# A change to a kernel

A Trainium2 kernel in raw Bass. Each change is traced through the code before it is run; then its result is given, and at the end why.

## The inputs

From the reference program:

~~~python
D_MODEL = 1024
BATCH = 1
SEQ = 512
DEPTH = 2
GRID_W = 64
CTX_LEN = 256
HEAD_DIM = 64
N_HEADS_A = 8
N_KV_A = 2
N_HEADS_B = 8
N_KV_B = 2
BRANCH_WIDTH = 512
CONV_K = 3
WINDOW = 128
Q_BLOCK = 128
N_BRANCH = 3
N_EXPERTS = 16
EXPERT_HIDDEN = 1024
CAPACITY_FACTOR = 2
ROPE_BASE = 10000.0
EPS = 1e-6
NEG_INF = -1e30
KV_A = N_KV_A * HEAD_DIM
KV_B = N_KV_B * HEAD_DIM
KV_END = 2 * KV_A + 2 * KV_B
OFF_QA = KV_END
OFF_QB = OFF_QA + N_HEADS_A * HEAD_DIM
OFF_CONV = OFF_QB + N_HEADS_B * HEAD_DIM
OFF_GATE = OFF_CONV + 3 * BRANCH_WIDTH
PROJ_WIDTH = OFF_GATE + N_BRANCH * D_MODEL
DEPTH_2 = 1
A_HEADS = D_MODEL // (2 * HEAD_DIM)
A_KV_HEADS = max(1, A_HEADS // 4)
A_WINDOW = 128
B_HEADS = D_MODEL // (2 * HEAD_DIM)
B_PATTERNS = ((128, 1), (512, 4), (2048, 16))
BLOCK = 128
ROPE_THETA = 10000.0
NEG = -1e30
A_WIDTH = A_HEADS * HEAD_DIM
A_KV_WIDTH = A_KV_HEADS * HEAD_DIM
B_WIDTH = B_HEADS * HEAD_DIM
MIX_WIDTH = A_WIDTH + B_WIDTH
IN_WIDTH = sum(IN_SPLITS)
def setup_inputs(seed=0):
    out = dict(first_inputs(seed))
    for name, value in second_inputs(seed + 1).items():
        if name != "x":
            out[name + "_2"] = value
    return out
def setup_inputs(seed=0):
    import zlib
    import numpy as np
    out = dict(_drawn_inputs(seed))
    spreads = {}
    factors = {'ctx': 3.119,
     'g_mix': 4.549,
     'g_ffn': 5.887,
     'qg_a': 8.0,
     'kg_a': 8.0,
     'qg_b': 8.0,
     'kg_b': 8.0,
     'sink_b': 8.0,
     'norm_gain_2': 2.706,
     'q_norm_a_2': 8.0,
     'k_norm_a_2': 8.0,
     'sinks_a_2': 8.0,
     'q_norm_b_2': 8.0,
     'k_norm_b_2': 8.0}
    for name, (base, spread) in spreads.items():
        noise = np.random.default_rng([zlib.crc32(name.encode()), seed]).standard_normal(out[name].shape)
        drawn = base * np.exp(spread * noise) if base else spread * noise
        out[name] = __import__('jax').numpy.asarray(drawn.astype(out[name].dtype))
    for name, factor in factors.items():
        out[name] = (out[name] * factor).astype(out[name].dtype)
    return out
~~~

## The kernel

This version passes the check below. Parts that the changes do not touch are left out, as marked.

~~~python
from contextlib import ExitStack
import numpy as np
import concourse.bass as bass
from concourse import mybir
F32 = mybir.dt.float32
ALU = mybir.AluOpType
ACT = mybir.ActivationFunctionType
AX = mybir.AxisListType
P = 128
D = 1024
KD = D // P
NX, NC = 512, 256
NT = NX + NC
DEPTH = 2
HD = 64
HEADS = 8
EPS = 1e-6
E = 16
# ... lines 19 to 72 left out
class Count:
    def __init__(self, sem, keys):
        self.sem, self.at = sem, {k: n + 1 for n, k in enumerate(keys)}
        assert len(self.at) == len(keys)
def program(nc, x, c, ctx_in, c_ctx, w_ada, b_ada, g_mix, g_ffn, w_in, qg_a, kg_a, qg_b, kg_b, sink_b, conv_w,
            w_branch, w_out, w_router, w_e_gate, w_e_up, w_e_down, norm_gain_2, w_in_2, q_norm_a_2, k_norm_a_2,
            sinks_a_2, q_norm_b_2, k_norm_b_2, w_out_2, consts, out):
    with ExitStack() as stack:
        def sb(name, shape):
            return stack.enter_context(nc.sbuf_tensor(name, shape, F32))
        def sem(name):
            return stack.enter_context(nc.semaphore(name))
        ps = stack.enter_context(nc.psum_tensor("ps", [P, 8 * 512], F32))
        ring = sb("ring", [P, RING, 8 * CH])
        xT = sb("xT", [P, KD, NT])
        hT = sb("hT", [P, KD * NT])
# ... lines 89 to 92 left out
        vbuf = sb("vbuf", [P, 2560])
# ... lines 94 to 105 left out
        sq = sb("sq", [P, NT])
        rs = sb("rs", [P, NT])
        pr = sb("prob", [P, 4, NT])
# ... lines 109 to 112 left out
        rden = sb("rden", [P, HEADS])
        lsum = sb("lsum", [P, 2, HEADS])
        sdif = sb("sdif", [P, HEADS])
        sexp = sb("sexp", [P, HEADS])
        route = sb("route", [P, 12 * E + QUAD])
        ident = con[:, C_ID:C_ID + P]
        prob, probT = pr[:, 0:2, :], pr[:, 2:4, :]
        cond = pr[0:2 * KD, 2, 0:P]
# ... lines 121 to 126 stand in the diff
        rden_t = rs[:, 0:4 * P].rearrange("p (k t) -> p k t", k=4)
        turned = [b[:].rearrange("p (b k a g t) -> p b k a g t", b=2, k=6, a=2, g=2) for b in (merged, hT)]
        h3 = hT[:].rearrange("p (k t) -> p k t", k=KD)
        m3 = merged[:].rearrange("p (k t) -> p k t", k=KD)
        tok = merged[:].rearrange("p (t d) -> p t d", t=6)
        q3 = qbuf[:].rearrange("p (k t) -> p k t", k=4)
        o4 = obuf[:].rearrange("p (b k t) -> p b k t", b=2, k=4)
# ... lines 134 to 140 left out
        sg2 = merged[:, 0:8 * NX].rearrange("p (k t) -> p k t", k=8)
        o2 = obuf[:, 0:8 * NX].rearrange("p (k t) -> p k t", k=8)
# ... lines 143 to 165 left out
        brep = pr[:, 3, 320:320 + 6 * E].rearrange("p (t e) -> p t e", t=6)
        rtok = lsum[:, 0, :]
        s_cond = sem("cond_loaded")
        s_ident, s_const, s_param, s_x, s_rope2, s_router, s_out = (sem(n) for n in (
# ... lines 170 to 177 stand in the diff
        s_phase = sem("phase_done")
        slot_free = sem("slot_found_free")
        TBANK = [2048, 2560]
        BANK = [0, 1024, 2048, 3072, 3584]
# ... lines 182 to 187 stand in the diff
            for st, i in streams:
                q0, mask = (i * P if st == "x" else NX + i * P), None
                if st == "c":
                    segs, lo, hi, tiles = [(0, NC, NX)], 0, NC, [4, 5]
                elif br == 0:
                    segs, lo, hi, tiles = [(0, NX, 0), (NX, NC, NX)], 0, NT, list(range(6))
                elif i == 0:
                    segs, lo, hi, tiles, mask = [(512, 2 * P, 0), (768, NC, NX)], 512, 1024, [0, 1, 4, 5], 3 * P
                else:
                    n = min(3, NX // P + 1 - i)
                    segs, lo, hi, mask = [(256, NC, NX), (512, n * P, (i - 1) * P)], 256, 512 + n * P, 0
# ... lines 199 to 203 left out
        def units_second(br):
            units = []
            for i in range(NX // P):
                a = max(0, i - 1) if br == 0 else 0
                n = (i - a + 1) * P
                for g in range(4):
                    heads = (g, 4 + g) if br == 0 else (2 * g, 2 * g + 1)
                    units.append(dict(br=br, q0=i * P, t=i, g=g, heads=heads, kj=0 if br == 0 else g, segs=[(0, n, a * P)],
                                      lo=0, hi=n, tiles=list(range(a, i + 1)),
                                      mask=M_BAND + 2 * P - n if br == 0 else M_DIL + 4 * P - n,
                                      vcols=(0, HD) if br == 0 else (P + heads[0] * HD, P + heads[1] * HD)))
            return units
        UNITS = {l: units_first(l, 0) + units_first(l, 1) for l in range(DEPTH)}
# ... lines 217 to 230 stand in the diff
                    order.append(("T", l, s - 1, 0))
                if s < n:
                    order.append(("E", l, s))
                    if s % 4 == 3 and (l, units[s]["br"]) in SINK:
                        order.append(("K", l, s // 4))
                if banks > 1:
                    order.append(("T", l, s - 1, 1))
                if s % 4 == 1 and s >= 5:
                    order.append(("R", l, s // 4 - 1))
                if s >= 3:
                    h, part = (s - 3) // 2, (s - 3) % 2
                    if h < n // 2:
                        order.append(("V", l, h, part))
                        if part and h % 2:
# ... lines 245 to 250 stand in the diff
            for j in jobs:
                order.append(j)
                if len(rots) > 1:
                    order.append(rots.pop(0))
                if sums:
                    t = sums.pop(0)
                    order.append(("hs",) + t)
# ... lines 258 to 264 left out
        def with_modulation(l, jobs):
# ... lines 266 to 270 left out
            order = []
            for j in jobs:
                order.append(j)
                if todo:
                    order.append(todo.pop(0))
            assert not todo
            return order
# ... lines 278 to 284 stand in the diff
                dense += [("wout", l, d), ("lg", l, d - 1)]
            dense.append(("lg", l, KD - 1))
            return pipelined(first) + attention_order(l) + with_modulation(l, dense)
# ... lines 288 to 294 stand in the diff
        FIRST = [("adf", 0, 1, q) for q in range(4)] + [("ns", 0), ("adft", 0, 1)]
        FIRST += [("adf", 0, 0, q) for q in range(4)] + [("adft", 0, 0), ("pv", 1)]
        every = FIRST + [j for n in range(3) for j in PLAN[n]]
        def of(*kinds):
            return [j for j in every if j[0] in kinds]
        def event(name, keys):
            return Count(sem(name), keys)
# ... lines 302 to 311 left out
        xT_ready, first_added = event("x_turned", list(range(1, KD, 2))), sem("first_squares_added")
# ... lines 313 to 320 left out
        cg_ready = event("conv_gate_copied", of("conv_c"))
        cu_used = event("conv_input_used", of("conv_x"))
# ... lines 323 to 327 left out
        rc_ready = event("row_sum_inverted", of("Q"))
        bank_jobs = [of("T", "R")[r::2] for r in range(2)]
        bank_of = {j: r for r in range(2) for j in bank_jobs[r]}
        tb_full = [event(f"turned_full{r}", bank_jobs[r]) for r in range(2)]
        tb_done = [event(f"turned_copied{r}", bank_jobs[r]) for r in range(2)]
        pv_done = event("values_summed", of("V"))
        oT_ready = event("outT_ready", of("O"))
        sig_ready = event("gate_sigmoid", of("gate", "silg"))
        gate_used = event("gate_used", of("branch", "silg"))
# ... lines 337 to 339 left out
        sil_sig = sem("cond_sigmoid")
        sil_ready = sem("cond_ready")
# ... lines 342 to 346 left out
        sel_ready, gT_ready, xs_ready = sem("selection_ready"), sem("gatesT_ready"), sem("expert_in_ready")
        hT_ready = sem("hidden_turned")
        eg_sig, hm_ready, y_ready = sem("expert_gate_sigmoid"), sem("expert_hidden"), sem("expert_out_copied")
# ... lines 350 to 356 stand in the diff
                    [("eg", 0), ("eu", 0), ("eg", 1), ("eu", 1), ("in", 0), ("ed", 0), ("in", 1), ("in", 2), ("ed", 1),
                     ("in", 3), ("out", 0), ("out", 1), ("out", 2), ("out", 3)]]
        PARTS = {"eg": 4, "eu": 4, "ed": 4, "in": 1, "out": 1}
# ... lines 360 to 383 left out
        chunk_end = []
# ... lines 385 to 395 left out
        def ring3(s, k=8):
            return ring[:, s, :].rearrange("p (k f) -> p k f", k=k)
# ... lines 398 to 407 left out
        ROUND = [[(w, half, kk, pair) for w, half in WEIGHT_ORDER[0] for kk in range(4) for pair in range(2)],
# ... lines 409 to 416 left out
        def expert_loads(l, i, r):
            if l == 0:
                w, half, kk, pair = ROUND[0][r]
# ... lines 420 to 424 left out
        def chunk_of(j):
            kind, l, t = j[0], j[1], j[2]
            if kind == "qk":
                n = int(t[2:] or 0)
                if t[0] == "k" and l < 2:
                    return ("kv", l, "ab".index(t[1])), 0
                if l < 2:
                    return (t[:2], l, n // 2), n % 2
                return ("k2a", 0) if t == "ka" else ({"qa": "q2a", "kb": "k2b", "qb": "q2b"}[t[:2]], n // 2), n % 2
            if kind == "v":
                return ((("kv", l, t), 1) if l < 2 else (("k2a", 0), 1) if t == 0 else (("v2b", t - 1), 0))
            if kind[:4] == "conv":
                return (kind, l, t // 2), t % 2
            if kind == "gate":
# ... lines 439 to 444 stand in the diff
        def chunk_dmas(key):
            name, l = key[0], key[1]
            if len(key) == 2:
# ... lines 448 to 462 left out
            if name[:4] == "conv":
                return plain(wi, OFF_CONV + {"b": 0, "c": 512, "x": 1024}[name[5]] + n * CH)
            if name == "branch":
                if key[2] < 2:
                    return by_heads(w_branch[l, key[2]], n * CH, CH, 8)
                return [((slice(None), 8, slice(0, 4), slice(0, CH)), cols(w_branch[l, key[2]], n * CH, CH))]
# ... lines 469 to 475 stand in the diff
            return [chunk_of(j)[0]] if j[0] in WEIGHTED else []
        LOOPC = {}
        for n, jobs in enumerate((FIRST + PLAN[0], PLAN[1], PLAN[2])):
# ... lines 479 to 511 left out
        def width(l, name):
            return NT if l == 0 or (l == 1 and name in ("ka", "kb")) else NX
        def halves(w):
            return [(0, 512)] + ([(512, w)] if w > 512 else [])
# ... lines 516 to 532 left out
        def last_rot(l, br):
            return ("rot", l, "qb3" if br else "qa3")
        def scored(p, a, u):
            return pr[:, 2 * (p % 2) + a, 0:u["hi"] - u["lo"]]
        def stats(tile, t, u, a):
            c = 2 * u["g"] + a
# ... lines 539 to 548 stand in the diff
            return ("v", l, 2 if (l, br) == (2, 1) else br)
        def first_of_branch(l, p):
            return p % (len(UNITS[l]) // 2) == 0
        o_number = {j[1:]: n for n, j in enumerate(of("O"))}
        of_pair = {}
        for j in of("T"):
            of_pair.setdefault(j[1:3], []).append(j)
        @block.tensor
        def _(pe):
# ... lines 558 to 564 left out
            def begin(key, slot=None):
                if slot is None:
                    slot, turn[0] = turn[0], (turn[0] + 1) % 3
                if slot == 2 and in_banks[0]:
                    for r in range(2):
                        pe.wait_ge(tb_done[r].sem, bank_at[r])
                    in_banks[0] = False
                n = used[slot]
                used[slot] += 1
                job[key] = [slot, n, None]
                if n:
                    pe.wait_ge(free[slot], n)
                return BANK[slot]
            def part(mm, key):
                slot = job[key][0]
                parts[slot] += 1
                mm.then_inc(full[slot], 1)
                job[key][2] = parts[slot]
            def begin_bank(j):
                r = bank_of[j]
                if not in_banks[0]:
                    pe.wait_ge(free[2], used[2])
                    in_banks[0] = True
                if bank_at[r]:
                    pe.wait_ge(tb_done[r].sem, bank_at[r])
                bank_at[r] += 1
                return TBANK[r]
            def weights(key):
                n = chunk_key[key]
                slot, value = chunk_at[n]
                pe.wait_ge(w_full[slot], value)
                return n, slot
            def need(ev, key):
                pe.wait_ge(ev.sem, ev.at[key])
# ... lines 599 to 609 left out
            def product(key, ph, lhs, rhs, w, nk):
                b = begin(key)
                for a, e in halves(w):
                    for k in range(nk):
                        if ph is not None and (ph, k, a) not in seen_h:
                            need(h_ready, ph + (k, a))
                            seen_h.add((ph, k, a))
                        mm = pe.matmul(ps[:, b + a:b + e], lhs[:, k, :], rhs[:, k, a:e], start=k == 0, stop=k == nk - 1)
# ... lines 618 to 624 stand in the diff
                    wd = width(l, j[2] if kind == "qk" else "")
                    if kind == "branch":
                        br, d = j[2], j[3]
                        if d == 0 and br == 2:
                            need(oc_ready, ("conv_b", l, 3))
                        elif d == 0:
                            need(oT_ready, ("O", l, TILES[l] * (br + 1) - 1))
                        product(j, None, w, q3 if br == 2 else o4[:, br], wd, 4)
                    elif kind == "wout":
                        if j[2] == 0 and l < 2:
                            need(gate_used, ("branch", l, 1, KD - 1))
                        elif j[2] == 0:
                            need(oT_ready, ("O", 2, 2 * TILES[2] - 1))
                        product(j, None, w, m3 if l < 2 else o2, wd, KD)
                    else:
                        product(j, (l, "mix"), w, h3, wd, KD)
                    chunk_end[cn] = (full[job[j][0]], job[j][2])
                elif kind == "v":
                    ck, m = chunk_of(j)
                    cn, slot = weights(ck)
                    n, nt = (P, 6) if l < 2 else (P, 4) if j[2] == 0 else (CH, 4)
                    b = begin(j)
# ... lines 647 to 652 left out
                elif kind == "adf":
# ... lines 654 to 658 left out
                    cn, slot = weights(j)
# ... lines 660 to 684 left out
                elif kind == "acc":
                    chunk_end[chunk_key[j]] = (acc_used.sem, acc_used.at[j])
# ... lines 687 to 703 left out
                elif kind == "rb":
# ... lines 705 to 709 left out
                    part(mm, j)
                elif kind == "rr":
                    need(diag_ready, ("rb", l))
                    b = begin(j)
                    for w in range(2):
                        mm = pe.matmul(ps[:, b + w * E:b + (w + 1) * E], ones[0:E, :], diag[:, w, :], start=True, stop=True)
                    part(mm, j)
# ... lines 717 to 722 stand in the diff
                    b = BANK[HEAD_SUMS]
                    for w, (a, e) in enumerate(halves(width(l, ""))):
                        mm = pe.matmul(ps[0:E, b + a:b + e], wrs[:, w, d, :], xT[:, d, a:e], start=d == 0, stop=d == KD - 1)
                    if d == KD - 1:
                        part(mm, ("lg", l))
# ... lines 728 to 754 left out
                elif kind == "T":
# ... lines 756 to 763 left out
                    mm.then_inc(tb_full[bank_of[j]].sem, 1)
                elif kind == "R":
                    need(rc_ready, ("Q",) + j[1:])
                    b = begin_bank(j)
                    for g in range(4):
                        mm = pe.transpose(ps[:, b + g * P:b + (g + 1) * P], sq[:, g * P:(g + 1) * P], ident)
                    mm.then_inc(tb_full[bank_of[j]].sem, 1)
                elif kind == "V":
                    h, late = j[2:]
                    u = UNITS[l][2 * h]
                    v = attn_bufs(l, u["br"])[2]
                    if first_of_branch(l, 2 * h) and not late:
                        need(v_ready, last_v(l, u["br"]))
                        pe.wait_ge(free[HEAD_SUMS], used[HEAD_SUMS])
                    n = o_number[l, h // 2]
                    if not late:
                        for r in range(2):
# ... lines 781 to 790 stand in the diff
                    for g, m, a in steps[cut:] if late else steps[:cut]:
                        r = slice(a * HD, (a + 1) * HD)
                        if own:
                            out_, exp_, col = ps[r, b + g * P:b + (g + 1) * P], exps[:, m, a, g, :], UNITS[l][2 * h + g]["vcols"][a]
                        else:
                            out_, exp_, col = ps[r, b:b + 2 * P], exps[:, m, a].rearrange("p g t -> p (g t)"), u["vcols"][a]
                        mm = pe.matmul(out_, v(tiles[m], col), exp_, start=m == 0, stop=m == len(tiles) - 1,
                                       tile_position=(0, a * HD))
                    mm.then_inc(pv_done.sem, 1)
            def experts(l):
# ... lines 801 to 848 left out
                with pe.Fori(0, ROUNDS) as i:
                    def take(key):
                        t, n, per, _, _ = loop_job[l, key]
                        pe.wait_ge(set_free[t], i * per + n)
# ... lines 853 to 855 left out
                    def experts_product(key, lhs):
                        w, half = key
# ... lines 858 to 897 left out
                    def turn_hidden(n):
                        half = n // 2
                        pe.wait_ge(hm_ready, i * 2 + (1 + half + half_base))
# ... lines 901 to 1043 left out
        def _(pool):
# ... lines 1045 to 1060 left out
            for t in range(NX // P):
                pool.wait_ge(out_copied.sem, out_copied.at[t])
                pool.dma_start(out[0, t * P:(t + 1) * P, :], tok[:, t, :]).then_inc(s_out, 16)
            pool.wait_ge(s_out, 16 * (NX // P))
        class Engine:
            def __init__(self, eng, step_sem):
                self.eng, self.step, self.n, self.phases = eng, step_sem, 0, 0
            def do(self, ins, ev=None, key=None):
                if ev is None:
                    self.n += 1
                    ins.then_inc(self.step, 1)
                    self.eng.wait_ge(self.step, self.n)
                else:
                    ins.then_inc(ev.sem, 1)
                    self.eng.wait_ge(ev.sem, ev.at[key])
            def need(self, ev, key):
                self.eng.wait_ge(ev.sem, ev.at[key])
            def read(self, key):
                slot, _, value = job[key]
                self.eng.wait_ge(full[slot], value)
                return BANK[slot]
            def release(self, key):
                self.eng.sem_inc(free[job[key][0]], 1)
# ... lines 1084 to 1088 left out
        def _(act):
            A = Engine(act, act_step)
            sc = nc.scalar
            def func(o, i, f, **kw):
                return sc.activation(o, i, f, **kw)
            load_params(act, 0)
            b = A.read(("cond", 0))
            func(tmpc[:, :], ps[:, b:b + 2 * KD], ACT.Sigmoid).then_inc(sil_sig, 1)
# ... lines 1097 to 1110 left out
            def norm(ph, w):
# ... lines 1112 to 1120 left out
                for a, e in halves(w):
                    for d in range(KD):
                        A.need(hpre, ph + (d, a))
                        shift = zero3[:, d, 0:1] if l == 2 else mod3[:, l, SH1 + d, a // 512:a // 512 + 1]
                        A.do(func(h3[:, d, a:e], h3[:, d, a:e], ACT.Identity, bias=shift,
                                  scale=amp4[:, l, 0, d, a // 512:a // 512 + 1]), h_ready, ph + (d, a))
            group_turned = []
            def run(j):
# ... lines 1129 to 1150 left out
                elif kind == "hs":
# ... lines 1152 to 1156 left out
                    root(roots[n % 2], j, width(*j[1:]), HD)
                elif kind == "v":
                    b = A.read(j)
                    if l < 2:
                        A.do(sc.copy(v4[:, j[2]], ps[:, b:b + NT].rearrange("p (t f) -> p t f", f=P)), v_ready, j)
                    else:
                        n, f0 = (P, 0) if j[2] == 0 else (CH, P + CH * (j[2] - 1))
# ... lines 1164 to 1174 stand in the diff
                    A.need(xw_ready, ("wout",) + j[1:])
                    A.do(func(h3[:, j[2], 0:w], xT[:, j[2], 0:w], ACT.Square), sq_ready, ("n", l, "ffn", j[2]))
                elif kind in ("gate", "silg"):
                    w = width(l, "")
                    n = j[3] if kind == "gate" else j[2]
                    b = A.read(j)
                    if kind == "gate" and n >= 2:
                        A.need(gate_used, ("branch", l, j[2], n - 2))
# ... lines 1183 to 1190 stand in the diff
                    u = UNITS[j[1]][j[2]]
                    for a in range(2):
                        A.need(s_ready, ("S",) + j[1:] + (a,))
                        A.do(func(scored(j[2], a, u), scored(j[2], a, u), ACT.Exp, bias=stats(nms, j[2] // 4, u, a), scale=-1.0,
# ... lines 1195 to 1198 left out
                elif kind == "T" and j[3] % 2 == 0:
                    r = bank_of[j]
                    A.need(tb_full[r], j)
                    if j[2] >= 4:
                        A.need(pv_done, ("V", j[1], j[2] // 2 - 2, 1))
                    A.do(sc.copy(*turned_to(j)), tb_done[r], j)
                elif kind == "R" and l < 2:
                    r = bank_of[j]
                    A.need(tb_full[r], j)
                    if j[2] > 0:
                        A.need(oT_ready, ("O", j[1], j[2] - 1))
                    A.do(sc.copy(rden_t, ps[:, TBANK[r]:TBANK[r] + 512].rearrange("p (k t) -> p k t", k=4)), tb_done[r], j)
                elif kind == "O":
                    last_rs[0] = (oT_ready, j)
            def experts(l):
                w = width(l, "")
                b = A.read(("lg", l))
                A.do(sc.copy(lgT[:, 0:w], ps[0:E, b:b + w]), lgT_ready, l)
                A.release(("lg", l))
                b = A.read(("ss", l))
                sums = ps[:, b:b + 2 * (w // P)].rearrange("p (t z) -> p t z", z=2)[:, :, 0]
# ... lines 1220 to 1231 left out
                def gathered(b, n, before):
                    m = 0
                    for d in (2 * n, 2 * n + 1):
                        for w_, (a, e) in enumerate(((0, 2 * P), (2 * P, 3 * P))[:groups - 1]):
                            o = b + d % 2 * 512
                            func(xs3[:, d, a:e], ps[:, o + a:o + e], ACT.Identity, bias=mod3[:, l, SH2 + d, w_:w_ + 1],
                                 scale=amp4[:, l, 1, d, w_:w_ + 1]).then_inc(xs_ready, 1)
# ... lines 1239 to 1245 left out
                with act.Fori(0, ROUNDS) as i:
                    def read(key):
                        t, _, _, f, per = loop_job[l, key]
                        act.wait_ge(set_full[t], i * per + f)
# ... lines 1250 to 1252 left out
                    def sigmoid(half):
                        b = read(("eg", half))
                        func(hid[:, half, 0:groups, :], ps[:, b:b + groups * 512].rearrange("p (g f) -> p g f", g=groups),
                             ACT.Sigmoid).then_inc(eg_sig, 1)
                        act.wait_ge(eg_sig, i * 2 + (1 + half + half_base))
                    def turned(n):
# ... lines 1259 to 1269 left out
                    def output_pair(pair):
                        b = read(("ed", pair))
                        sc.copy(ye[:, pair, :], ps[:, b:b + D]).then_inc(y_ready, 1)
# ... lines 1273 to 1278 left out
                    def output(half):
# ... lines 1280 to 1282 left out
                        act.wait_ge(y_ready, i * 2 + (1 + half + half_base))
# ... lines 1284 to 1295 left out
                    if l == 0:
                        b = read(("gt", 1))
                        sc.copy(gTc, ps[:, b:b + NC]).then_inc(gT_ready, 1)
# ... lines 1299 to 1340 left out
        def _(dve):
# ... lines 1342 to 1357 left out
            v.tensor_tensor(silc[:, :, 1], tmpc[:, KD:2 * KD], ps[:, b + KD:b + 2 * KD], ALU.mult).then_inc(sil_ready, 1)
# ... lines 1359 to 1375 left out
            def accumulate(j):
# ... lines 1377 to 1381 left out
                for k in range(2):
                    weight = ring3(slot, 2)[:, k, :]
                    for w in range(2):
                        s = silc[:, 2 * q + k, w:w + 1]
                        if q == 0 and k == 0:
                            ins = v.tensor_scalar(macc[:, w, :], weight, s, None, ALU.mult)
                        else:
                            ins = v.scalar_tensor_tensor(macc[:, w, :], weight, s, macc[:, w, :], ALU.mult, ALU.add)
# ... lines 1390 to 1393 left out
            def modulation_group(j):
# ... lines 1395 to 1397 left out
                for w in range(2):
                    ins = v.tensor_tensor(mod3[:, l, 8 * g:8 * (g + 1), w].rearrange("p (r h) -> p r h", h=2),
# ... lines 1400 to 1410 left out
            def modulation_first(j):
                g = j[2]
                b = V.read(j)
                for h in range(2):
                    bias = pv[:, 0, PB_ADA + 8 * g + h:PB_ADA + 8 * (g + 1):2].unsqueeze(2).broadcast_to([P, 4, 2])
                    ins = v.tensor_tensor(mod3[:, 0, 8 * g + h:8 * (g + 1):2, :],
# ... lines 1417 to 1434 left out
            def run(j):
# ... lines 1436 to 1467 left out
                elif kind == "rot":
# ... lines 1469 to 1471 left out
                    b = V.read(j)
                    V.do(v.tensor_tensor(turn_term, ps[:, b:b + NX], con[:, C_SIN:C_SIN + NX], ALU.mult))
                    V.release(j)
# ... lines 1475 to 1495 stand in the diff
                    V.do(v.tensor_tensor(y[:, 0:w], y[:, 0:w], ps[:, b:b + w], ALU.mult), oc_ready, j)
                    V.release(j)
                elif kind == "branch":
                    br, d = j[2], j[3]
                    g = probT[:, d % 2, 0:w]
                    V.need(sig_ready, ("gate", l, br, d))
                    b = V.read(j)
                    if br == 2:
                        V.do(v.tensor_tensor(m3[:, d, 0:w], g, ps[:, b:b + w], ALU.mult), gate_used, j)
                        V.release(j)
                    else:
                        V.do(v.tensor_tensor(g, g, ps[:, b:b + w], ALU.mult))
                        V.release(j)
# ... lines 1509 to 1518 stand in the diff
                    for n in range(2):
                        ins = v.tensor_tensor(wrs[:, n], wr[:, :, :], amp4[:, l, 1, :, n].unsqueeze(2).broadcast_to([P, KD, E]), ALU.mult)
                        if n:
                            V.do(ins, rw_ready, j)
                        else:
                            V.do(ins)
# ... lines 1525 to 1535 left out
                elif kind == "lg" and j[2]:
                    d = j[2]
                    V.need(sq_ready, ("n", l, "ffn", d))
                    ins = v.tensor_tensor(h3[:, 0, 0:w], h3[:, 0, 0:w], h3[:, d, 0:w], ALU.add)
# ... lines 1540 to 1543 left out
                elif kind == "wout":
                    d = j[2]
                    b = V.read(j)
                    for a, e in halves(w):
                        if l < 2:
                            ins = v.scalar_tensor_tensor(xT[:, d, a:e], ps[:, b + a:b + e],
# ... lines 1550 to 1558 left out
                elif kind == "S":
# ... lines 1560 to 1572 left out
                        V.do(v.tensor_tensor_reduce(scored(j[2], a, u), ps[:, b + u["lo"]:b + u["hi"]], mask, -SCALE, least,
                                                    ALU.add, ALU.min, stats(nms, t, u, a)), s_ready, j + (a,))
                        V.release(j + (a,))
                    if j[2] % 4 == 3 and (l, u["br"]) in SINK:
                        sink = by_pair(sinks[:, SINK[l, u["br"]], :])
                        V.do(v.tensor_tensor(sinkd[:, t % 2, :].rearrange("p (g a) -> p g a", a=2), sink,
                                             nms[:, t % 2, :].rearrange("p (g a) -> p g a", a=2), ALU.add), sd_ready, ("K", j[1], t))
                elif kind == "Q":
                    t = j[2]
                    V.need(p_ready, ("E", l, 4 * t + 3, 1))
                    if (l, t // TILES[l]) in SINK:
                        V.need(sx_ready, ("K", l, t))
                        V.do(v.tensor_tensor(lsum[:, t % 2, :], lsum[:, t % 2, :], sinke[:, t % 2, :], ALU.add))
# ... lines 1586 to 1593 stand in the diff
                    if j[2] >= 4:
                        V.need(pv_done, ("V", j[1], j[2] // 2 - 2, 1))
                    V.do(v.tensor_copy(*turned_to(j)), tb_done[r], j)
                elif kind == "R" and l == 2:
                    r = bank_of[j]
                    br, t = divmod(j[2], TILES[2])
                    sg = sg2[:, 4 * br:4 * br + 4, t * P:(t + 1) * P]
                    V.need(tb_full[r], j)
                    V.do(v.tensor_tensor(sg, sg, ps[:, TBANK[r]:TBANK[r] + 512].rearrange("p (k t) -> p k t", k=4), ALU.mult),
                         tb_done[r], j)
# ... lines 1604 to 1610 stand in the diff
                        V.need(tb_done[bank_of["R", l, j[2]]], ("R", l, j[2]))
                        V.do(v.tensor_tensor(o4[:, br, :, tt], rden_t, sums, ALU.mult), oT_ready, j)
                    else:
                        V.do(v.tensor_tensor(o2[:, 4 * br:4 * br + 4, tt], sg2[:, 4 * br:4 * br + 4, tt], sums, ALU.mult), oT_ready, j)
            def experts(l):
                w = width(l, "")
                segs = halves(w)
                nt = w // P
                gates = gates3[:, 0:nt, :]
                def of_token(stat):
                    return stat[:, 0:nt].unsqueeze(2).broadcast_to([P, nt, E])
# ... lines 1622 to 1654 left out
                def four_of(n, t0, tiles, e0):
                    lo = (6 * n + t0) * E
                    return bass.AP(route[:, :].tensor, e0 + lo, [[12 * E + QUAD, P], [E, tiles], [1, QUAD]])
                def select(e0, before):
                    n = 0
                    for tiles, t0, cap, sel, gsel in ((4, 0, CX, selx, gselx), (2, 4, CC, selc, gselc))[:2 - l]:
# ... lines 1661 to 1663 left out
                        slot, gate = (four_of(n_, t0, tiles, e0).unsqueeze(3).broadcast_to(shape) for n_ in range(2))
# ... lines 1665 to 1667 left out
                        v.tensor_tensor(g4, s4, gate, ALU.mult).then_inc(sel_ready, 1)
# ... lines 1669 to 1674 left out
                with dve.Fori(0, ROUNDS) as i:
                    count = [0]
                    def step(ins):
                        count[0] += 1
                        ins.then_inc(dve_step, 1)
                        dve.wait_ge(dve_step, i * per_round + (V.n + count[0]))
                    def read(key):
                        t, _, _, f, per = loop_job[l, key]
                        dve.wait_ge(set_full[t], i * per + f)
# ... lines 1684 to 1689 left out
                    def hidden(half):
                        g = hid[:, half, 0:groups, :]
                        dve.wait_ge(eg_sig, i * 2 + (1 + half + half_base))
                        step(v.tensor_tensor(g, g, banks(("eg", half)), ALU.mult))
                        release(("eg", half))
                        v.tensor_tensor(g, g, banks(("eu", half)), ALU.mult).then_inc(hm_ready, 1)
                        dve.wait_ge(hm_ready, i * 2 + (1 + half + half_base))
# ... lines 1697 to 1730 left out
def kernel(**inputs):
# ... lines 1732 to 1735 left out
    for name in _INS + ["consts"]:
        a = constants() if name == "consts" else np.ascontiguousarray(inputs[name])
        arrays[f"in_{name}"] = a
        args.append(nc.dram_tensor(f"in_{name}", a.shape, mybir.dt.from_np(a.dtype), kind="ExternalInput").ap())
    args.append(nc.dram_tensor("out_x", (1, NX, D), F32, kind="ExternalOutput").ap())
    program(nc, *args)
    return run_bass_kernel_spmd(nc, [arrays], core_ids=[0]).results[0]["out_x"]
~~~

## The check

Each version is built for the chip and then run in the instruction-level simulator with its race detector on. The run must end, and the outputs must be finite and agree with the reference within bounds. A version can fail by a data race, a semaphore race, a deadlock, NaN or inf, wrong values, a read of memory that it has not written, or a refusal by the build. The simulator fills memory that was never written with NaN and refuses most reads of bytes that still belong to an earlier tile.

## Change 1, to the kernel above

~~~diff
--- before.py
+++ after.py
@@ -121,6 +121,9 @@
         roots = [rs, pr[:, 1, :]]
         squares = [sq, pr[:, 2, :]]
         turn_term = pr[:, 0, 0:NX]
+        conv_u = vbuf[:, 2 * D - NX:2 * D + NC]
+        turned_band = hT[:].rearrange("p (k t) -> p k t", k=KD)[:, :, NX:NT].rearrange(
+            "p (b k a) (g t) -> p b k a g t", b=2, k=2, g=2)
         mrow = [sq[:, n * CH:(n + 1) * CH] for n in (1, 2)]
         mrow2 = sq[:, CH:3 * CH].rearrange("p (w f) -> p w f", w=2)
         macc = vbuf[:, 0:2 * D].rearrange("p (w f) -> p w f", w=2)
@@ -170,8 +173,8 @@
             "ident_loaded", "const_loaded", "param_loaded0", "x_loaded", "rope2_loaded", "router_loaded", "out_stored"))
         s_param = [s_param, sem("param_loaded1")]
         w_full = [sem(f"weights_landed{i}") for i in range(RING)]
-        full = [sem(f"psum_full{i}") for i in range(4)]
-        free = [sem(f"psum_free{i}") for i in range(4)]
+        full = [sem(f"psum_full{i}") for i in range(5)]
+        free = [sem(f"psum_free{i}") for i in range(5)]
         set_full = [sem(f"set_full{i}") for i in range(2)] + [sem("turn_full")]
         set_free = [sem(f"set_free{i}") for i in range(2)] + [sem("turn_free")]
         act_step, dve_step = sem("act_step"), sem("dve_step")
@@ -182,6 +185,7 @@
         SET = [0, 1536, 3072]
         TURN = 2
         HEAD_SUMS = 3
+        SIDE = 4
         def units_first(l, br):
             units = []
             streams = [("x", i) for i in range(NX // P)] + ([("c", i) for i in range(NC // P)] if l == 0 else [])
@@ -217,14 +221,29 @@
         UNITS[2] = units_second(0) + units_second(1)
         TILES = {l: len(UNITS[l]) // 8 for l in UNITS}
         SINK = {(0, 1): 0, (1, 1): 1, (2, 0): 2}
+        def side_steps(l):
+            steps = []
+            if l == 2:
+                for d in range(4, 8):
+                    steps += [[("side", l, "silg", d, 0, q)] for q in range(4)]
+                    steps[-1].append(("silg", l, d))
+                return steps
+            for m in range(4):
+                for w in ("conv_c", "conv_x"):
+                    for a in range(2 - l):
+                        steps += [[("side", l, w, m, a, q)] for q in range((4, 2)[a])]
+                        steps[-1].append((w, l, m, a))
+            return steps
         def attention_order(l):
             units = UNITS[l]
             n = len(units)
-            order = []
+            order, side = [], side_steps(l)
             for s in range(n + 3):
                 banks = (len(units[s - 1]["tiles"]) + 1) // 2 if 1 <= s <= n else 0
                 if s < n:
                     order.append(("S", l, s))
+                if side:
+                    order += side.pop(0)
                 if s % 4 == 0 and 4 <= s <= n:
                     order.append(("Q", l, s // 4 - 1))
                 if banks:
@@ -245,6 +264,7 @@
                             order.append(("O", l, h // 2))
                 if banks > 2:
                     order.append(("T", l, s - 1, 2))
+            assert not side
             return order
         def pipelined(jobs):
             order, sums, rots = [], [], []
@@ -278,7 +298,7 @@
         def plan_layer(l):
             first = [("qk", l, "ka"), ("qk", l, "kb")] + [("qk", l, f"{w}{j}") for w in ("qa", "qb") for j in range(4)]
             first += [("v", l, 0), ("v", l, 1)]
-            conv = [(f"conv_{w}", l, m) for hf in range(2) for w in "cxb" for m in (2 * hf, 2 * hf + 1)]
+            conv = [("conv_b", l, m) for m in range(4)]
             gates = {br: [(w, l, br, d) for d in range(KD) for w in ("gate", "branch")] for br in range(3)}
             dense = conv + gates[2] + gates[0] + gates[1] + [("rb", l), ("wout", l, 0), ("rr", l)]
             for d in range(1, KD):
@@ -288,7 +308,7 @@
         def plan_second():
             first = [("qk", 2, "ka"), ("v", 2, 0)] + [("qk", 2, f"qa{j}") for j in range(4)]
             first += [("qk", 2, f"kb{j}") for j in range(4)] + [("qk", 2, f"qb{j}") for j in range(4)]
-            first += [("v", 2, 1), ("v", 2, 2)] + [("silg", 2, d) for d in range(8)]
+            first += [("v", 2, 1), ("v", 2, 2)] + [("silg", 2, d) for d in range(4)]
             return pipelined(first) + attention_order(2) + [("wout", 2, d) for d in range(KD)]
         PLAN = {0: plan_layer(0), 1: plan_layer(1), 2: plan_second()}
         PH = [(0, "mix"), (0, "ffn"), (1, "mix"), (1, "ffn"), (2, "mix")]
@@ -350,7 +370,7 @@
         out_copied = event("out_copied", list(range(NX // P)))
         ROUNDS = E // QUAD
         job = {}
-        used, parts = [0] * 4, [0] * 4
+        used, parts = [0] * 5, [0] * 5
         turn = [0]
         SET_JOBS = [[("eg", 0), ("eu", 0), ("eg", 1), ("eu", 1), ("in", 0), ("in", 1), ("in", 2), ("ed", 0), ("ed", 1),
                      ("in", 3), ("out", 0), ("out", 1), ("out", 2), ("out", 3)],
@@ -439,6 +459,8 @@
                 return ("gate", l, t, j[3] // 2), j[3] % 2
             if kind == "branch":
                 return ("branch", l, t, j[3] // 2), j[3] % 2
+            if kind == "side":
+                return chunk_of((t, l, j[3]))
             if kind == "silg":
                 return ("g2a" if t < 4 else "g2b", t % 4 // 2), t % 2
             return (("wout", l, t // 2) if l < 2 else ("wout2", t // 2)), t % 2
@@ -469,7 +491,7 @@
             if name == "gate":
                 return plain(wi, OFF_GATE + key[2] * D + n * CH)
             return plain(w_out[l], n * CH)
-        WEIGHTED = ("qk", "v", "conv_c", "conv_x", "conv_b", "gate", "branch", "silg", "wout")
+        WEIGHTED = ("qk", "v", "conv_c", "conv_x", "conv_b", "gate", "branch", "silg", "side", "wout")
         def chunk_keys(j):
             if j[0] in ("adf", "acc"):
                 return [j]
@@ -539,10 +561,12 @@
             return tile[:, t % 2, c:c + 1]
         def by_pair(row):
             return row.rearrange("p (a g) -> p g a", a=2)
+        def exps_of(l, p):
+            return turned_band if l == 2 and p < len(UNITS[2]) // 2 else turned[l == 2]
         def turned_to(j):
             l, p, b = j[1:]
             n = min(2, len(UNITS[l][p]["tiles"]) - 2 * b)
-            to = turned[l == 2][:, p // 2 % 2, 2 * b:2 * b + n, :, p % 2, :]
+            to = exps_of(l, p)[:, p // 2 % 2, 2 * b:2 * b + n, :, p % 2, :]
             at = TBANK[bank_of[j]]
             return to, ps[:, at:at + n * 256].rearrange("p (k a t) -> p k a t", k=n, a=2)
         def last_v(l, br):
@@ -618,7 +642,24 @@
                 part(mm, key)
             def run(j):
                 kind, l = j[0], j[1]
-                if kind in ("qk", "conv_c", "conv_x", "conv_b", "gate", "silg", "branch", "wout"):
+                if kind == "side":
+                    w, m, a, q = j[2:]
+                    key = (w, l, m) + ((a,) if l < 2 else ())
+                    cn, slot = weights(chunk_of(j)[0])
+                    if q == 0:
+                        if key[0] == "conv_c" and m == 0 and a == 0 or key == ("silg", 2, 4):
+                            pe.wait_ge(free[HEAD_SUMS], used[HEAD_SUMS])
+                        begin(key, SIDE)
+                    lo, hi, per = (0, 512, 2) if a == 0 else (512, NT, 4)
+                    for k in range(per * q, per * (q + 1)):
+                        mm = pe.matmul(ps[:, BANK[SIDE]:BANK[SIDE] + hi - lo], ring3(slot)[:, k, m % 2 * P:(m % 2 + 1) * P],
+                                       h3[:, k, lo:hi], start=k == 0, stop=k == KD - 1)
+                    if k == KD - 1:
+                        part(mm, key)
+                        chunk_end[cn] = (full[SIDE], job[key][2])
+                elif kind in ("conv_c", "conv_x") or kind == "silg" and j in job:
+                    pass
+                elif kind in ("qk", "conv_b", "gate", "silg", "branch", "wout"):
                     ck, m = chunk_of(j)
                     cn, slot = weights(ck)
                     w = ring3(slot)[:, :, m * P:(m + 1) * P]
@@ -717,6 +758,7 @@
                 elif kind == "lg":
                     d = j[2]
                     if d == 0:
+                        pe.wait_ge(free[SIDE], used[SIDE])
                         begin(("lg", l), HEAD_SUMS)
                         need(rw_ready, ("rb", l))
                     need(xw_ready, ("wout", l, d))
@@ -781,10 +823,10 @@
                             last = [t for t in bank_jobs[r] if t[0] == "T" and t[1] == l and t[2] // 2 == h]
                             if last:
                                 need(tb_done[r], last[-1])
-                        if h % 2 == 0 and n >= 2:
-                            pe.wait_ge(oT_ready.sem, n - 1)
-                    b = BANK[3 + n % 2] + h % 2 * 2 * P
-                    exps = turned[l == 2][:, h % 2]
+                        if h % 2 == 0 and n:
+                            pe.wait_ge(oT_ready.sem, n)
+                    b = BANK[HEAD_SUMS] + h % 2 * 2 * P
+                    exps = exps_of(l, 2 * h)[:, h % 2]
                     tiles, own = u["tiles"], (l, u["br"]) == (2, 1)
                     steps = [(g, m, a) for g in (range(2) if own else (None,)) for m in range(len(tiles)) for a in range(2)]
                     cut = len(steps) // 4 * 2 or 1
@@ -1164,11 +1206,12 @@
                         A.do(sc.copy(v2[:, :, f0:f0 + n], ps[:, b:b + 4 * n].rearrange("p (t f) -> p t f", f=n)), v_ready, j)
                     A.release(j)
                 elif kind == "conv_c":
-                    w = width(l, "")
+                    m, a = j[2:]
+                    lo, hi = ((0, 512), (512, NT))[a]
                     b = A.read(j)
-                    if j[2] >= 2:
-                        A.need(cu_used, ("conv_x", l, j[2] - 2))
-                    A.do(sc.copy(prob[:, j[2] % 2, 0:w], ps[:, b:b + w]), cg_ready, j)
+                    if m:
+                        A.need(cu_used, ("conv_x", l, m - 1, a))
+                    A.do(sc.copy(conv_u[:, lo:hi], ps[:, b:b + hi - lo]), cg_ready, j)
                     A.release(j)
                 elif kind == "lg":
                     w = width(l, "")
@@ -1183,8 +1226,11 @@
                     elif kind == "gate" and j[2] < 2:
                         A.need(gate_used, ("branch", l, 2 if j[2] == 0 else 0, KD - 2 + n))
                     elif kind == "silg" and n >= 2:
-                        A.need(gate_used, ("silg", l, n - 2))
-                    A.do(func(probT[:, n % 2, 0:w], ps[:, b:b + w], ACT.Sigmoid), sig_ready, j)
+                        A.need(gate_used, ("silg", l, n - 1 - (n < 4)))
+                    if kind == "gate":
+                        A.do(func(probT[:, n % 2, 0:w], ps[:, b:b + w], ACT.Sigmoid), sig_ready, j)
+                    else:
+                        A.do(func(rs[:, 0:w] if n >= 4 else probT[:, n % 2, 0:w], ps[:, b:b + w], ACT.Tanh, scale=0.5), sig_ready, j)
                     if kind == "gate":
                         A.release(j)
                 elif kind == "E":
@@ -1475,21 +1521,17 @@
                     V.do(v.tensor_tensor(t, t, con[:, C_COS:C_COS + NX], ALU.mult))
                     V.do(v.tensor_tensor(t, t, turn_term, ALU.add), q_ready, j)
                 elif kind == "conv_x":
-                    m = j[2]
-                    u, y = prob[:, m % 2], q3[:, m]
+                    m, half = j[2:]
+                    a, e = ((0, 512), (512, NT))[half]
+                    u, y = conv_u, q3[:, m]
                     tap = [pv[:, l, PCONV + 4 * t + m:PCONV + 4 * t + m + 1] for t in range(3)]
-                    V.need(cg_ready, ("conv_c", l, m))
+                    V.need(cg_ready, ("conv_c", l, m, half))
                     b = V.read(j)
-                    V.do(v.tensor_tensor(u[:, 0:w], u[:, 0:w], ps[:, b:b + w], ALU.mult))
+                    V.do(v.tensor_tensor(u[:, a:e], u[:, a:e], ps[:, b:b + e - a], ALU.mult))
                     V.release(j)
-                    V.do(v.tensor_scalar(y[:, 0:w], u[:, 0:w], tap[1], None, ALU.mult))
-                    for a, e in halves(w):
-                        V.do(v.scalar_tensor_tensor(y[:, a + 1:e], u[:, a:e - 1], tap[0], y[:, a + 1:e], ALU.mult, ALU.add))
-                        ins = v.scalar_tensor_tensor(y[:, a:e - 1], u[:, a + 1:e], tap[2], y[:, a:e - 1], ALU.mult, ALU.add)
-                        if e == w:
-                            V.do(ins, cu_used, j)
-                        else:
-                            V.do(ins)
+                    V.do(v.tensor_scalar(y[:, a:e], u[:, a:e], tap[1], None, ALU.mult))
+                    V.do(v.scalar_tensor_tensor(y[:, a + 1:e], u[:, a:e - 1], tap[0], y[:, a + 1:e], ALU.mult, ALU.add))
+                    V.do(v.scalar_tensor_tensor(y[:, a:e - 1], u[:, a + 1:e], tap[2], y[:, a:e - 1], ALU.mult, ALU.add), cu_used, j)
                 elif kind == "conv_b":
                     y = q3[:, j[2]]
                     b = V.read(j)
@@ -1509,10 +1551,10 @@
                         V.do(v.tensor_tensor(m3[:, d, 0:w], m3[:, d, 0:w], g, ALU.add), gate_used, j)
                 elif kind == "silg":
                     d = j[2]
-                    g = probT[:, d % 2, 0:w]
+                    g = rs[:, 0:w] if d >= 4 else probT[:, d % 2, 0:w]
                     V.need(sig_ready, j)
                     b = V.read(j)
-                    V.do(v.tensor_tensor(sg2[:, d, :], g, ps[:, b:b + w], ALU.mult), gate_used, j)
+                    V.do(v.scalar_tensor_tensor(sg2[:, d, :], g, 1.0, ps[:, b:b + w], ALU.add, ALU.mult), gate_used, j)
                     V.release(j)
                 elif kind == "rb":
                     dve.wait_ge(s_router, 16 * (l + 1))
@@ -1586,8 +1628,9 @@
                     V.do(v.reciprocal(rden[:, :], lsum[:, t % 2, :]))
                     if t > 0:
                         V.need(tb_full[bank_of["R", l, t - 1]], ("R", l, t - 1))
-                    V.do(v.tensor_copy(sq[:, 0:NX].rearrange("p (c d) -> p c d", d=HD),
-                                       rden[:, :].unsqueeze(2).broadcast_to([P, HEADS, HD])), rc_ready, j)
+                    V.do(v.tensor_scalar(sq[:, 0:NX].rearrange("p (c d) -> p c d", d=HD),
+                                         rden[:, :].unsqueeze(2).broadcast_to([P, HEADS, HD]), 0.5 if l == 2 else 1.0, None, ALU.mult),
+                         rc_ready, j)
                 elif kind == "T" and j[3] % 2 == 1:
                     r = bank_of[j]
                     V.need(tb_full[r], j)
@@ -1604,7 +1647,7 @@
                 elif kind == "O":
                     br, t = divmod(j[2], TILES[l])
                     V.need(pv_done, ("V", l, 2 * j[2] + 1, 1))
-                    b = BANK[3 + o_number[j[1:]] % 2]
+                    b = BANK[HEAD_SUMS]
                     sums = ps[:, b:b + 512].rearrange("p (k t) -> p k t", k=4)
                     tt = slice(t * P, (t + 1) * P)
                     if l < 2:
~~~

### Trace

1. The hunks, in order.
 - Views: `conv_u` = vbuf columns 1536:2304 (768 wide). `turned_band` = columns 512:768 of each of the 8 hT blocks.
 - `full`, `free`, `used` and `parts` grow to 5 entries. `SIDE = 4` is BANK[4] = 3584, bank 7.
 - `side_steps` spreads conv_c, conv_x and silg 4..7 over the attention steps, with an assert that none is left.
 - Plans: dense keeps only conv_b, and the layer 2 `first` keeps silg 0..3.
 - `chunk_of` and `WEIGHTED` learn "side". `exps_of` picks the band for layer 2, branch 0.
 - PE: a side job, skips for its consumer jobs, a `free[SIDE]` wait at lg 0, and V always in bank 6 with `oT_ready >= n`.
 - ACT: conv_c goes by halves into `conv_u`; silg uses Tanh and, for n >= 4, rs.
 - DVE: conv_x by halves, silg as (g+1)*ps, Q scaled by 0.5 in layer 2, O from bank 6.

2. Do the steps fit? Layer 0 has per m: conv_c 4+2 and conv_x 4+2 = 12, so 48 over four m. Units are 6 tiles * 4 * 2 = 48, and the loop has 51 trips. Layer 1 has 8*4 = 32 steps against 32 units. Layer 2 has 16 steps, s = 0..15, of 35 trips. `assert not side` holds. For k, a=0 has per=2 with q 0..3 and a=1 has per=4 with q 0..1; both cover 0..7, with start at k=0 and stop at k=7.

3. Are the keys consistent? PE begins `("conv_c", l, m, a)` or `("silg", 2, d)`. The plan's jobs have the same tuples, so `V.read(j)`, `A.read(j)` and release find slot 4. `cg_ready` and `cu_used` are built from the four-element jobs, and each is incremented once per job. For silg 0..3 `j in job` is false, so product runs; for 4..7 it is true and PE skips.

4. Weight chunks: m=0 and m=1 share chunk 0, visited c,x,c,x. Gate and branch chunks already alternate this way. `chunk_end[cn]` is overwritten at each finished group, so its last value is m=1's last half. The list construction and ring depth are left out.

5. Bank 7 in time. Head sums over 768 columns from 3072 span banks 6 and 7. The first side group waits `free[HEAD_SUMS] >= used`, closing hs before side. At lg 0, also 768 wide, `pe.wait_ge(free[SIDE], used[SIDE])` closes side before lg. Between side groups, `begin(key, SIDE)` waits for every earlier release. Can an open side accumulation lose its bits? has_written clears by bank and quadrant, as the Trainium skill's PSUM page states. Between its steps PE writes S, T, R and V; V is now only at 3072 + 0 or 256, bank 6, T and R use 2048 and 2560. S's slots are in left-out lines, but BANK[4] is reached only by explicit slot 4.

6. Bank 6 lost its double buffer. Tile n's first V waits `oT_ready >= n`, meaning O of n-1 has read the bank. Could this stall for ever? O of tile t is placed at s=4t+6, its R at 4t+5, and the next V at 4t+7. O precedes the wait, and its inputs precede O. Trip n=0 needs no O; n=1 waits 1; layer 1 starts at n=12 and waits 12. No cycle there.

7. Other new waits: conv_x q=0 at step s+1 waits for ACT's conv_c release. ACT reaches conv_c before E s, needing S up to s-1 and cu_used of m-1, all issued earlier. No cycle.

8. `conv_u`: v4 for l<2 is 2*6*128 = 1536 columns, ending where conv_u starts if it begins at vbuf 0; its view is left out. macc covers 0:2048, so it overlaps, but acc jobs are in the dense part, after DVE has passed all conv_x and the last `pv_done`. ACT rewrites half a of conv_u only after `cu_used` of (m-1, a), incremented by the last tap reading it. The taps stop at 512, as the old per-half loop did, so values agree.

9. conv_x writes `q3[:, m]` = qbuf while attention is running. Do queries live there? `attn_bufs` is left out. Layer 0 queries for both branches need 2*4*768 = 6144 columns, exactly obuf and twice qbuf, and O writes tile t of o4 after that tile's S. That suits queries kept in obuf, but the printed lines do not decide it. This remains open.

10. Layer 2 exps. Side reads hT columns 0:512 of each block until s=15; T for p<16 writes only 512:768. Band branch 0 has at most 2 tiles, so k=2 is enough, and each (g t) run of 256 is contiguous. At p=16, s=17, whole-hT writing starts: the copies wait `tb_full` from transposes after the side matmuls, and the tensor engine page says matmuls complete in program order. p=16 uses columns 0:3072, which are band blocks 0..3, read by h=6; T waits V 6 part 1. p=18 uses 3072 on, read by h=7; it waits V 7. Closed by `pv_done`, `j[2] // 2 - 2`.

11. rs in layer 2: silg 4 is at s=3. Does a late hs still read rs? ACT has by then done E 0..2, needing `s_ready` from DVE, which follows every hs. Layer 2's R does not copy to rden_t. silg 5 waits gate_used of silg 4; n=2,3 still wait n-2. probT for silg 0..3 is read by DVE before DVE's first S write.

12. Arithmetic: x*sigmoid(x) = 0.5*x*(1+tanh(x/2)). silg stores twice that, for all eight d; Q multiplies rden by 0.5 after sinks are added, R multiplies it into sg2 for each tile, and O uses it. R of branch 1 starts at s=21, after silg 7 at s=15. The DVE operation has one PSUM tensor input and writes SBUF, which is legal. Tanh and Exp share a table set.

13. Removed work in dense: the first branch-2 gate writes pr[:, 2] without a DVE wait. Its `A.read` waits a PE product issued after every T, so transposes reading pr are complete. The dense list shrinks from 78 to 4+48+3+14+1 = 70 jobs for `assert not todo`; the todo list is left out. With 4 acc chunks per group and 12 groups less 2 done first, even 10 groups at 6 jobs would be 60. Layer 0's four remaining groups, if placed first, take about 24 slots, ahead of rb at slot 52.

14. Weighing: bank 7, bank 6, hT, rs and conv_u each have a closing wait. The riskiest new access is the early write of qbuf by conv_x, which no printed line closes; sizes make separate query storage likely. Second is bank 7 shared with head sums, closed by the `free[HEAD_SUMS]` and `free[SIDE]` waits. No printed line leads to a failure, so a pass is expected.

Verdict before the run: it passes the check (chance of passing: 80 in 100).

### Result

The version passed the check. It also gave the right result on a Trainium2 chip.

## Why change 1 passed

A near version failed with a data race:

~~~text
PsumBankConflict: PSUM bank conflict (core 0): DVE READ(ps) and the earlier PE WRITE(ps) both use PSUM bank 6, partitions 0-31, and nothing orders them: the earlier instruction is PE instruction #524 and engine DVE is only synchronized with PE instructions through #519.
Prior Instruction I-738 :  PE Matmult out=[dt.float32@ps_set+3328:[[4096, 64], [1, 256]]] in=[dt.float32@merged_set+4096:[[6144, 128], [1, 256]], dt.float32@vbuf_set+256:[[2560, 128], [1, 64]]] start_tensor_calc=False stop_tensor_calc=False tile_size=(128, 64) tile_position=(0, 0) 
[cut]
~~~

From that version to this one (the hunks that bear on the fault; 3 others are left out):

~~~diff
--- before.py
+++ after.py
@@ -261,6 +261,6 @@
                     if h < n // 2:
                         order.append(("V", l, h, part))
-                if s % 4 in (1, 2) and s >= 5:
-                    order.append(("O", l, 2 * (s // 4 - 1) + (s % 4 == 2)))
+                        if part and h % 2:
+                            order.append(("O", l, h // 2))
                 if banks > 2:
                     order.append(("T", l, s - 1, 2))
@@ -818,5 +818,5 @@
                         need(v_ready, last_v(l, u["br"]))
                         pe.wait_ge(free[HEAD_SUMS], used[HEAD_SUMS])
-                    n = o_number[l, h]
+                    n = o_number[l, h // 2]
                     if not late:
                         for r in range(2):
@@ -824,6 +824,6 @@
                             if last:
                                 need(tb_done[r], last[-1])
-                        if n >= 2:
-                            pe.wait_ge(oT_ready.sem, n - 1)
+                        if h % 2 == 0 and n:
+                            pe.wait_ge(oT_ready.sem, n)
                     b = BANK[HEAD_SUMS] + h % 2 * 2 * P
                     exps = exps_of(l, 2 * h)[:, h % 2]
@@ -1646,17 +1646,14 @@
                          tb_done[r], j)
                 elif kind == "O":
-                    hh = j[2] % 2
-                    br, t = divmod(j[2] // 2, TILES[l])
-                    V.need(pv_done, ("V", l, j[2], 1))
-                    b = BANK[HEAD_SUMS] + hh * 2 * P
-                    sums = ps[:, b:b + 2 * P].rearrange("p (k t) -> p k t", k=2)
+                    br, t = divmod(j[2], TILES[l])
+                    V.need(pv_done, ("V", l, 2 * j[2] + 1, 1))
+                    b = BANK[HEAD_SUMS]
+                    sums = ps[:, b:b + 512].rearrange("p (k t) -> p k t", k=4)
                     tt = slice(t * P, (t + 1) * P)
-                    two = slice(2 * hh, 2 * hh + 2)
                     if l < 2:
-                        V.need(tb_done[bank_of["R", l, j[2] // 2]], ("R", l, j[2] // 2))
-                        V.do(v.tensor_tensor(o4[:, br, two, tt], rden_t[:, two], sums, ALU.mult), oT_ready, j)
+                        V.need(tb_done[bank_of["R", l, j[2]]], ("R", l, j[2]))
+                        V.do(v.tensor_tensor(o4[:, br, :, tt], rden_t, sums, ALU.mult), oT_ready, j)
                     else:
-                        own = slice(4 * br + 2 * hh, 4 * br + 2 * hh + 2)
-                        V.do(v.tensor_tensor(o2[:, own, tt], sg2[:, own, tt], sums, ALU.mult), oT_ready, j)
+                        V.do(v.tensor_tensor(o2[:, 4 * br:4 * br + 4, tt], sg2[:, 4 * br:4 * br + 4, tt], sums, ALU.mult), oT_ready, j)
             def experts(l):
                 w = width(l, "")
~~~

Bank 6 could most easily have broken. Change 1 puts every value sum at `b = BANK[HEAD_SUMS] + h % 2 * 2 * P`, so the sums of every tile share one bank. With `BANK[3 + n % 2]` the two halves of a tile already shared a bank, but successive tiles alternated between two.

For even `h`, `pe.wait_ge(oT_ready.sem, n)` holds PE until O of the previous tile has read the bank. Odd `h` needs no such wait. O is listed once per tile and needs `("V", l, 2 * j[2] + 1, 1)`, so DVE cannot read until PE has finished both halves.

The near version had one O per half. O of an even `h` read 3072:3328, while V of `h + 1` needed only `oT_ready.sem, n - 1`, that is, the O of two halves before. PE could therefore write 3328 onwards during that read. The message shows this pair: a DVE read of `ps` against PE #524 at `ps_set+3328`, with DVE synchronized only through #519. The O instruction is not named, but the code leaves it as the likely reader.

The columns are disjoint. The deciding rule, in both the message and the Trainium skill's PSUM page, is that two engines must be ordered per bank and 32-partition quadrant.

Bank 7 is kept apart by the `free[HEAD_SUMS]` wait before the first side group and the `free[SIDE]` wait at lg 0.

The trace in hindsight. The forecast was right. Step 6 decided it: it placed O of tile t at s=4t+6, the next V at 4t+7, and read the even-half wait correctly. It tested that wait mainly for deadlock and did not spell out why an odd half never meets a DVE read. 

Step 9 left open whether the early writes of `q3` meet live queries. The passing run reports no race and right values there, though the lines of `attn_bufs` remain unprinted. Step 4's ring depth, step 8's start of `v4` and step 13's count of modulation jobs also rested on left-out lines or a guess. The build completed, so `assert not todo` held.

To carry over. When PSUM double buffering is dropped and halves of a result share one bank, check that each PE write waits for every earlier DVE read of that bank, and that each read waits for every earlier write, even where the columns are disjoint.
